# A change to a kernel

A Trainium2 kernel in raw Bass. Each change is traced through the code before it is run; then its result is given, and at the end why.

## The inputs

From the reference program:

~~~python
D_MODEL = 1024
BATCH = 1
SEQ = 512
DEPTH = 1
N_HEADS = 8
N_KV_GROUPS = 2
GROUP_SIZE = N_HEADS // N_KV_GROUPS
HEAD_DIM = 64
NSA_WIDTH = N_HEADS * HEAD_DIM
KV_WIDTH = N_KV_GROUPS * HEAD_DIM
CMP_STRIDE = 16
CMP_BLOCK = 2 * CMP_STRIDE
CMP_HIDDEN = 256
SEL_BLOCK = 64
SEL_PER_CMP = SEL_BLOCK // CMP_STRIDE
N_SELECT = 16
WINDOW = 512
Q_BLOCK = 128
LRU_WIDTH = 512
LRU_BLOCKS = 8
LRU_BLOCK_DIM = LRU_WIDTH // LRU_BLOCKS
CONV_WIDTH = 4
LRU_C = 8.0
N_BUCKETS = 32
MAX_DISTANCE = 128
N_BRANCHES = 2
EPS = 1e-6
NEG = -1e30
FORCE_SCORE = 1e9
IN_SIZES = (NSA_WIDTH, 6 * KV_WIDTH, NSA_WIDTH, 3 * N_HEADS, LRU_WIDTH, LRU_WIDTH, N_BRANCHES * D_MODEL)
D_IN = NSA_WIDTH + 6 * KV_WIDTH + NSA_WIDTH + 3 * N_HEADS + LRU_WIDTH + LRU_WIDTH + N_BRANCHES * D_MODEL
M_HEADS = 4
M_HEAD_DIM = 128
M_WIDTH = M_HEADS * M_HEAD_DIM
CHUNK = 64
D_HEADS = 4
D_HEAD_DIM = 64
D_V_DIM = 2 * D_HEAD_DIM
D_WIDTH = D_HEADS * D_V_DIM
ROPE_THETA = 500000.0
ROPE_DIM = D_HEAD_DIM // 4
def setup_inputs(seed=0):
    out = dict(first_inputs(seed))
    for name, value in second_inputs(seed + 1).items():
        if name != "x":
            out[name + "_2"] = value
    return out
def setup_inputs(seed=0):
    import zlib
    import numpy as np
    out = dict(_drawn_inputs(seed))
    spreads = {}
    factors = {'q_norm_gain': 7.312,
     'k_norm_gain': 5.484,
     'cmp_b1': 7.085,
     'lru_ba': 8.0,
     'lru_bx': 8.0,
     'norm1_w_2': 6.824,
     'b_igate_2': 64.0,
     'conv_b_2': 57.942,
     'mlstm_norm_w_2': 5.03,
     'q_norm_w_2': 8.0,
     'k_norm_w_2': 8.0,
     'lam_q1_2': 64.0,
     'lam_k1_2': 64.0,
     'lam_q2_2': 8.0,
     'lam_k2_2': 8.0,
     'subln_w_2': 4.897,
     'norm2_w_2': 2.866,
     'b_rg_2': 6.79,
     'b_re_2': 5.318}
    for name, (base, spread) in spreads.items():
        noise = np.random.default_rng([zlib.crc32(name.encode()), seed]).standard_normal(out[name].shape)
        drawn = base * np.exp(spread * noise) if base else spread * noise
        out[name] = __import__('jax').numpy.asarray(drawn.astype(out[name].dtype))
    for name, factor in factors.items():
        out[name] = (out[name] * factor).astype(out[name].dtype)
    return out
~~~

## The kernel

This version passes the check below. Parts that the changes do not touch are left out, as marked.

~~~python
import numpy as np
import concourse.bass as bass
from concourse import mybir
F32 = mybir.dt.float32
I32 = mybir.dt.int32
U32 = mybir.dt.uint32
ALU = mybir.AluOpType
ACT = mybir.ActivationFunctionType
AX = mybir.AxisListType
S, D = 512, 1024
NT = 4
NEG = -1e30
# ... lines 13 to 64 left out
    def __init__(self, sem, step=1):
        self.sem, self.step, self.n, self.values = sem, step, 0, {}
    def up(self, *name):
        self.n += self.step
        self.values[name] = self.n
        return self.sem, self.step
    def at(self, *name):
        return self.sem, self.values.get(name, 0)
# ... lines 73 to 75 left out
        self.free, self.filled = (free, n), (full, 1)
        self.full, self.read, self.out = (full, n + 1), (free, 1), (free, n + 1)
# ... lines 78 to 84 left out
    def take(self, lo, hi, *name):
        i = self.turn.get((lo, hi), lo)
        self.turn[lo, hi] = lo + (i + 1 - lo) % (hi - lo)
        u = self.uses[name] = Use(self.aps[i], self.fulls[i], self.frees[i], self.n[i])
        self.n[i] += 1
        return u
    def use(self, *name):
        return self.uses.get(name) or Use(self.aps[0], self.fulls[0], self.frees[0], 0)
# ... lines 93 to 95 left out
    def wait_ge(self, sem, value):
        if self.seen.get(str(sem), 0) < value:
            self.e.wait_ge(sem, value)
            self.seen[str(sem)] = value
# ... lines 100 to 102 left out
    def take(self, *a, **k):
        return self
# ... lines 105 to 114 left out
def build(nc, A, out, CD, COFF, CSMALL):
    counts = []
    def sig(*names, step=1):
        made = [Count(nc.alloc_semaphore(n), step) for n in names]
        counts.extend(made)
        return made if len(made) > 1 else made[0]
# ... lines 121 to 123 left out
    X = sbuf("X", NT * D)
    HT = sbuf("HT", 8 * S)
# ... lines 126 to 132 left out
    B = Banks([nc.alloc_psum_tensor(f"PS{i}", [128, 512], F32).ap() for i in range(8)],
              [nc.alloc_semaphore(f"bank{i}_full") for i in range(8)],
              [nc.alloc_semaphore(f"bank{i}_free") for i in range(8)])
# ... lines 136 to 144 left out
    xs = X.rearrange("p (i d) -> p i d", i=NT)
    hT = HT.rearrange("p (c t) -> p c t", c=8)
    ident, ones = k("ident"), k("ones")
    eps, one = k("eps"), k("one")
    def tile(i):
        return slice(i * 128, (i + 1) * 128)
    def wv(slot, kc, nw):
        return W[slot][:, 0:kc * nw].rearrange("p (c n) -> p c n", c=kc)
    def wsrc(w, n0, nw):
        return w.rearrange("(c p) n -> p c n", p=128)[:, :, n0:n0 + nw]
# ... lines 155 to 168 left out
    HS, HR = small(48), small(48)
# ... lines 170 to 173 left out
    KCT = small(31)
# ... lines 175 to 181 left out
    CSM, SC = small(8), small(248)
    NMASK = SC[:, 0:128]
    scv = SC.rearrange("p (h c) -> p h c", h=8)
# ... lines 185 to 212 left out
    QT = area(2048).rearrange("p (c t) -> p c t", c=4)
# ... lines 214 to 218 left out
    BC = area(4 * 248).rearrange("p (i h c) -> p i h c", i=4, h=8)
# ... lines 220 to 237 left out
    YT = QT
# ... lines 239 to 244 left out
    w1in, w2in = A["w_in"], A["w_in_2"][0]
# ... lines 246 to 284 left out
    half_t = [hT[:, 4 * a:4 * a + 4, 256 * b:256 * b + 256] for a in range(2) for b in range(2)]
# ... lines 286 to 336 left out
    x_in = sig(*[f"x{i}_in" for i in range(NT)], step=16)
# ... lines 338 to 343 left out
    ring = sig(*[f"ring{i}_in" for i in range(4)], step=16)
# ... lines 345 to 348 left out
    part_in = sig("ada_half0_in", "ada_half1_in", step=16)
    b1_in = sig("b1_in", step=16)
# ... lines 351 to 356 stand in the diff
    lru_act, lru_dve, gate_act = sig("lru_act", "lru_dve", "gate_act")
    sel_act, sel_dve = sig("sel_act", "sel_dve")
# ... lines 359 to 370 left out
    dmax_dve, dexp_act, diff_dve, hd_act = sig("dmax_dve", "dexp_act", "diff_dve", "hd_act")
    om_act, om_dve = sig("om_act", "om_dve")
# ... lines 373 to 379 stand in the diff
    def act_loads(act, wa):
        act.dma_start(K[:, 0:129], CD[:, 0:129]).then_inc(*consts_in.up())
# ... lines 382 to 421 left out
    def pe_norm(pe, wp):
        u = B.take(0, 8, "gain")
# ... lines 424 to 435 stand in the diff
            wp.wait_ge(*u.free)
            wp.wait_ge(*norm_dve.at("xn", i))
# ... lines 438 to 440 left out
    def act_norm(act, wa):
        def turned(i):
            u = B.use("xT", i, 1)
            wa.wait_ge(*B.use("gain").out)
            wa.wait_ge(*u.full)
# ... lines 446 to 451 stand in the diff
            wa.wait_ge(*norm_act.at("sum", i))
            wa.wait_ge(*consts_in.at())
            act.activation(RS[:, i:i + 1], SS[:, i:i + 1], ACT.Sqrt, bias=eps, scale=1.0 / D).then_inc(*norm_act.up("root", i))
            if i:
# ... lines 456 to 461 stand in the diff
        dve.tensor_copy(NGC, u.ap[:, 0:8]).then_inc(*u.read)
        def turned(i):
            u = B.use("xT", i, 0)
            wd.wait_ge(*B.use("gain").out)
            wd.wait_ge(*u.full)
            dve.tensor_tensor(hT[:, 0:4, tile(i)], u.ap.rearrange("p (c t) -> p c t", c=4), fv(NGC[:, 0:1], [[1, 4], [0, 128]]),
                              ALU.mult).then_inc(*u.read)
        for i in range(NT):
            wd.wait_ge(*norm_act.at("root", i))
            dve.reciprocal(RS[:, i:i + 1], RS[:, i:i + 1]).then_inc(*norm_dve.up("rs", i))
            wd.wait_ge(*norm_dve.at("rs", i))
            dve.tensor_scalar(xn1[:, i, :], xs[:, i, :], RS[:, i:i + 1], None, ALU.mult).then_inc(*norm_dve.up("xn", i))
# ... lines 474 to 482 stand in the diff
    def pe_line(pe, wp, lines):
        for j in lines:
            u = B.take(0, 8, "line", j)
            wp.wait_ge(*u.free)
            wp.wait_ge(*line_in.at())
            wp.wait_ge(*ones_set.at())
            pe.matmul(u.ap[0:8, :], REL[0:33, :], LM[0:33, j * 512:(j + 1) * 512], start=True, stop=True).then_inc(*u.filled)
    def dve_line(dve, wd, lines):
        for j in lines:
            u = B.use("line", j)
            wd.wait_ge(*u.full)
            dve.tensor_copy(LINE[0:8, j * 512:(j + 1) * 512], u.ap[0:8, :]).then_inc(*u.read)
# ... lines 495 to 504 left out
    def pe_bias(pe, wp):
# ... lines 506 to 511 left out
        for i in range(NT):
            u = B.take(0, 8, "bc", i)
# ... lines 514 to 517 left out
    def pe_cols(pe, wp):
        u = B.take(0, 8, "cols")
        wp.wait_ge(*u.free)
        wp.wait_ge(*rows_in.at())
        pe.transpose(u.ap[:, 0:nA], ROWA[0:nA, :], ident[0:nA, 0:nA])
        pe.transpose(u.ap[:, 128:128 + nB], ROWB[0:nB, :], ident[0:nB, 0:nB]).then_inc(*u.filled)
    def act_bias(act, wa):
# ... lines 525 to 529 left out
        for i in range(NT):
            u = B.use("bc", i)
            wa.wait_ge(*u.full)
            act.activation(BC[:, i].rearrange("p h c -> p (h c)"), u.ap[:, 0:248], ACT.Copy).then_inc(*u.read)
    def dve_cols(dve, wd):
        wd.wait_ge(*more_in.at())
        u = B.use("cols")
        wd.wait_ge(*u.full)
# ... lines 538 to 544 stand in the diff
        sp.dma_start(wv(2, 8, 512), wsrc(w1in, 1816, 512)).then_inc(*ring[2].up("u"))
    def pe_tokens(pe, wp, name, slot, nw, tiles=range(NT)):
        for i in tiles:
            u = B.take(0, 8, name, i)
            wp.wait_ge(*u.free)
            wp.wait_ge(*ring[slot].at(name))
            wait_hT(wp, i)
# ... lines 552 to 563 stand in the diff
            u = B.use("q", i)
            wa.wait_ge(*u.full)
            wa.wait_ge(*B.use("bc", 3).full)
            act.activation(QR[:, i, :].rearrange("p (r g d) -> p g r d", r=4, g=2),
                           u.ap.rearrange("p (g r d) -> p g r d", g=2, r=4), ACT.Copy).then_inc(*u.read)
    def act_kw(act, wa, tiles):
        for i in tiles:
            u = B.use("kw", i)
            wa.wait_ge(*u.full)
            act.activation(KV[:, i, 256:512], u.ap[:, 0:256], ACT.Copy)
            act.activation(SG[:, i, :], u.ap[:, 256:280], ACT.Copy).then_inc(*u.read)
    def act_headnorm(act, wa):
# ... lines 576 to 578 left out
        wa.wait_ge(*B.use("kw", 3).out)
# ... lines 580 to 584 left out
        act.activation(HR, HS, ACT.Sqrt, bias=eps, scale=1.0 / 64).then_inc(*hn_act.up("root"))
    def dve_headnorm(dve, wd):
        wd.wait_ge(*hn_act.at("q"))
        dve.tensor_reduce(HS[:, 0:32], SQ.rearrange("p (n d) -> p n d", d=64), AX.X, ALU.add)
        for j in range(2):
            wd.wait_ge(*hn_act.at("k", j))
            dve.tensor_reduce(HS[:, 32 + 8 * j:40 + 8 * j], GBC[:, 512 * j:512 * j + 512].rearrange("p (n d) -> p n d", d=64),
                              AX.X, ALU.add).then_inc(*hn_dve.up("sum", j))
        wd.wait_ge(*hn_act.at("root"))
# ... lines 594 to 609 left out
    def pe_u(pe, wp, ms):
        for m in ms:
# ... lines 612 to 614 left out
            for c in range(8):
                t = pe.matmul(u.ap, wv(2, 8, 512)[:, c, tile(m)], hT[:, c, :], start=c == 0, stop=c == 7)
# ... lines 617 to 624 left out
    def dve_clear(dve, wd):
        wd.wait_ge(*B.use("xT", 3, 1).out)
# ... lines 627 to 642 left out
    def pe_blocks(pe, wp):
        for kk in range(2):
            for g in range(2):
                u = B.take(0, 8, "st", kk, g)
                wp.wait_ge(*u.free)
                wp.wait_ge(*B.use("kv", 3).out)
# ... lines 649 to 666 left out
    def dve_st(dve, wd):
        wd.wait_ge(*B.use("cols").out)
        for kk in range(2):
            dve.memset(ST[kk][:, :, 62:64], 0.0).then_inc(*hn_dve.up("pad", kk))
            for g in range(2):
                u = B.use("st", kk, g)
                wd.wait_ge(*u.full)
                for h in range(2):
                    pr = slice(64 * h, 64 * h + 64)
                    t = dve.tensor_tensor(ST[kk][pr, :, g * 31:(g + 1) * 31], fv(u.ap[pr, h:h + 1], [[2, 16], [16, 31]]),
                                          fv(ca["pe"][pr, 16 * kk:16 * kk + 1], [[1, 16], [0, 31]]), ALU.add)
                t.then_inc(*u.read)
    def act_turns(act, wa):
        wa.wait_ge(*hn_dve.at("qg"))
        wa.wait_ge(*ada_dve.at(EARLY - 1, 7))
        for r in range(4):
            u = B.use("qT", r)
            wa.wait_ge(*u.full)
            act.activation(QT[:, r, :], u.ap, ACT.Identity, scale=QG).then_inc(*u.read)
# ... lines 686 to 698 left out
    def sp_cmp(sp, ws):
        for kk in range(2):
            if kk:
                sp_early(sp, ws, range(0, 5))
            ws.wait_ge(*B.use(("kv", "q")[kk], 3).full)
# ... lines 704 to 752 left out
    def act_cmp(act, wa):
# ... lines 754 to 756 left out
        act.activation(CR[0:31, :], CS[0:31, :], ACT.Sqrt, bias=eps[0:31], scale=1.0 / 64).then_inc(*cmp_act.up("root"))
    def dve_cmp(dve, wd):
# ... lines 759 to 764 left out
        wd.wait_ge(*cmp_act.at("root"))
# ... lines 766 to 781 left out
    def act_gates(act, wa):
        u = B.use("kcT")
        wa.wait_ge(*u.full)
        act.activation(KCT, u.ap[:, 0:31], ACT.Identity, scale=ca["kg"][:, 0:1]).then_inc(*u.read)
# ... lines 786 to 792 left out
        wa.wait_ge(*B.use("kw", 3).out)
# ... lines 794 to 799 left out
    def act_scalars(act, wa):
        wa.wait_ge(*B.use("cols").out)
        act.activation(L1, ca["lam"], ACT.Exp, scale=-1.0).then_inc(*spl_act.up("exp"))
        wa.wait_ge(*spl_dve.at("one"))
        act.activation(L3, L2, ACT.Ln).then_inc(*spl_act.up("ln"))
        wa.wait_ge(*rope_dve.at("angle"))
        act.activation(SIN, RD, ACT.Sin).then_inc(*rope_act.up("sin"))
        act.activation(SH, RD, ACT.Sin, scale=0.5).then_inc(*rope_act.up("half"))
        wa.wait_ge(*rope_dve.at("dots"))
        act.activation(LV[0:1, 0:2], LV[0:1, 0:2], ACT.Exp).then_inc(*rope_act.up("lam"))
    def dve_scalars(dve, wd):
# ... lines 811 to 847 left out
        turn("lv", dve.tensor_tensor(LV[0:1, 2:3], LV[0:1, 1:2], LV[0:1, 0:1], ALU.subtract))
# ... lines 849 to 854 left out
    ATT_PARTS = 16
# ... lines 856 to 858 left out
    def sp_attention(sp, ws):
        sp_early(sp, ws, range(5, EARLY))
        ws.wait_ge(*B.use("kw", 3).full)
        for r in range(4):
            for g in range(2):
                n = 128 * r + 64 * g
                sp.dma_start(wv(3, 8, 512)[:, :, n:n + 64],
                             wsrc(w1in, 1280 + 256 * g + 64 * r, 64)).then_inc(*ring[3].up("gn"))
        ws.wait_ge(*B.use("hid").full)
        sp.dma_start(wv(1, 8, 512), wsrc(w1in, 2328, 512)).then_inc(*ring[1].up("gl"))
        ws.wait_ge(*B.use("u", 3).full)
        sp.dma_start(wv(2, 8, 512), wsrc(w1in, 2840, 512)).then_inc(*ring[2].up("ga", 0))
        ws.wait_ge(*B.use("gn", 3).full)
        sp.dma_start(wv(3, 8, 512), wsrc(w1in, 3352, 512)).then_inc(*ring[3].up("ga", 1))
    def pe_gate(pe, wp, name, slot, m, quarter):
# ... lines 874 to 877 left out
        w = wv(slot, 8, 512)
        for c in (2 * quarter, 2 * quarter + 1):
            t = pe.matmul(u.ap, w[:, c, tile(m)], hT[:, c, :], start=c == 0, stop=c == 7)
        if quarter == 3:
            t.then_inc(*u.filled)
    def pe_compressed(pe, wp, i, x):
# ... lines 884 to 898 stand in the diff
            wp.wait_ge(*sel_dve.at("p", i))
            for h4 in range(4):
                t = pe.transpose(u.ap[0:31, tile(h4)], scv[:, 4 * (ph - 3) + h4, :], ident)
            t.then_inc(*u.filled)
    def pe_values(pe, wp, p):
# ... lines 904 to 909 left out
        if p % 8 == 4:
            wp.wait_ge(*B.use("ct", i, 1).out)
            wp.wait_ge(*B.use("cmp", 1).out)
            for g in range(2):
                gr = slice(64 * g, 64 * g + 64)
                pe.matmul(u.ap[gr, :], VC[0:31, gr], PCT[g][0:31, :], start=False, stop=False)
        for j in range(i + 1):
            for g in range(2):
                gr = slice(64 * g, 64 * g + 64)
# ... lines 919 to 922 left out
    def pe_ada(pe, wp, p):
        kind, quarter = divmod(PARTS[p], 4)
        a = ada_sum(p)
        u = B.take(0, 8, "ada", p) if p < EARLY else B.take(6, 7, "ada", p) if p < ATT_PARTS else B.take(6, 8, "ada", p)
        wp.wait_ge(*u.free)
        wp.wait_ge(*ada_dve.at(p, 7))
        if kind in (2, 5):
            wp.wait_ge(*bars_dve.at(p))
            pe.matmul(u.ap[:, 0:256], ones, a, start=True, stop=True).then_inc(*u.filled)
        else:
            for j in range(2):
                t = pe.matmul(u.ap[:, j:j + 1], a[:, tile(j)], ones[:, 0:1], start=True, stop=True)
            t.then_inc(*u.filled)
    PARTS = [nb for kind in (0, 1, 3, 4, 2, 5) for nb in range(4 * kind, 4 * kind + 4)]
    def pe_attention(pe, wp):
        for step in range(STEPS):
            p, r = ada_at(step)
            if r == 2 and EARLY < p <= ATT_PARTS:
                pe_ada(pe, wp, p - 1)
# ... lines 942 to 949 left out
            if step < NU and step % 2 == 0:
# ... lines 951 to 956 left out
                for g in range(2):
                    gr = slice(64 * g, 64 * g + 64)
                    pe.matmul(u[g].ap[:, 0:n], QT[gr, r, tile(i)], KT[gr, br, 0:n], start=True, stop=True).then_inc(*u[g].filled)
# ... lines 960 to 980 left out
    def act_lru(act, wa, step):
# ... lines 982 to 989 left out
        if step == 12:
            wa.wait_ge(*lru_dve.at("t", 3))
            act.activation(glf, glf, ACT.Sqrt, scale=2.0).then_inc(*lru_act.up("root"))
# ... lines 993 to 995 left out
    def dve_lru(dve, wd, step):
# ... lines 997 to 1009 left out
        if 13 <= step < 17:
# ... lines 1011 to 1014 left out
            wd.wait_ge(*lru_act.at("root"))
# ... lines 1016 to 1043 left out
            act.activation((IG1, RG)[half][:, x // 4, :], u.ap, ACT.Copy).then_inc(*u.read)
    def dve_compressed(dve, wd, i, x):
# ... lines 1046 to 1059 stand in the diff
            wd.wait_ge(*sel_dve.at("max", i))
            dve.tensor_tensor(scv, scv, fv(CSM, [[1, 8], [0, 31]]), ALU.subtract).then_inc(*sel_dve.up("sub", i))
        if ph == 2:
            wd.wait_ge(*sel_act.at("exp", i))
            dve.tensor_reduce(CSM, scv, AX.X, ALU.add).then_inc(*sel_dve.up("sum", i))
# ... lines 1065 to 1069 left out
            dve.tensor_tensor(scv, scv, fv(k("maskc")[:, i * 31:i * 31 + 1], [[0, 8], [1, 31]]), ALU.mult).then_inc(*sel_dve.up("mask", i))
            wd.wait_ge(*sel_dve.at("mask", i))
            dve.tensor_tensor(scv, scv, fv(CSM, [[1, 8], [0, 31]]), ALU.mult).then_inc(*sel_dve.up("p", i))
    def act_compressed(act, wa, i, x):
        ph = x - 4
        if i == NT:
            return
        if ph == 1:
            wa.wait_ge(*sel_dve.at("sub", i))
            act.activation(SC, SC, ACT.Exp, scale=-1.0).then_inc(*sel_act.up("exp", i))
        if 2 < ph < 5:
            u = B.use("ct", i, ph - 3)
            wa.wait_ge(*u.full)
            wa.wait_ge(*(av_pe.at(8 * i - 4) if i else B.use("hid").full))
            act.activation(PCT[ph - 3][0:31, :], u.ap[0:31, :], ACT.Copy).then_inc(*u.read)
    def act_attention(act, wa):
        for step in range(STEPS):
# ... lines 1087 to 1110 left out
    def pool_attention(pool, wg):
        wada = A["w_ada_2"][0].rearrange("(c p) n -> p c n", p=128)
        for step in range(NU + 2):
            p, half = divmod(step - 34, 4)
            p += EARLY
            if EARLY <= p < ATT_PARTS and half in (0, 2):
# ... lines 1117 to 1125 left out
    EADA = [glf.rearrange("p (c n) -> p c n", c=8), QT.rearrange("p c t -> p (c t)").rearrange("p (c n) -> p c n", c=8)]
    EACC = KT.rearrange("p b t -> p (b t)")
    def ada_sum(p):
        if p < EARLY:
            return EACC[:, 256 * (p % 4):256 * (p % 4) + 256]
        return ACC[p % 2] if p < ATT_PARTS else (ACC + [TY[:, 0:256]])[(p - ATT_PARTS + 2) % 3]
    def dve_ada(dve, wd, p, lo, hi):
        a = ada_sum(p)
        s = ada_stage(p)
        wt = EADA[p % 2] if p < EARLY else STAGE[s].rearrange("p (c n) -> p c n", c=8)
        for c in range(lo, hi):
            if p < EARLY:
                wd.wait_ge(*early_ada_in[p % 2].at(p))
            elif c % 4 == 0:
                wd.wait_ge(*(part_in[c // 4].at(p) if p < ATT_PARTS else stage_in[s].at(p)))
            if c == 0:
                if p < 4:
                    wd.wait_ge(*B.use("xT", 3, 1).full)
                elif p < EARLY:
                    wd.wait_ge(*B.use("ada", p - 4).full)
                elif p < EARLY + 2:
                    wd.wait_ge(*av_pe.at(12))
                elif p == ATT_PARTS:
                    wd.wait_ge(*B.use("acc", 3).full)
                else:
                    wd.wait_ge(*B.use("ada", p - 2 if p < ATT_PARTS else p - 3).full)
                dve.tensor_scalar(a, wt[:, 0, :], ca["c2"][:, 0:1], None, ALU.mult).then_inc(*ada_dve.up(p, 0))
            else:
                wd.wait_ge(*ada_dve.at(p, c - 1))
                dve.scalar_tensor_tensor(out=a, in0=wt[:, c, :], scalar=ca["c2"][:, c:c + 1], in1=a,
                                         op0=ALU.mult, op1=ALU.add).then_inc(*ada_dve.up(p, c))
        kind, quarter = divmod(PARTS[p], 4)
        if hi == 8 and kind in (2, 5):
            r = slice(32 * (kind // 3), 32 * (kind // 3) + 1)
            wd.wait_ge(*bars_in.at())
            wd.wait_ge(*ada_dve.at(p, 7))
            dve.tensor_tensor(a[r, :], a[r, :], BAR[r, 256 * quarter:256 * quarter + 256], ALU.add).then_inc(*bars_dve.up(p))
    def ada_stage(p):
        return 0 if p < ATT_PARTS else 2 + p % 2
    def dve_mod(dve, wd, p):
        kind, quarter = divmod(PARTS[p], 4)
        u = B.use("ada", p)
        if kind in (2, 5):
            o0 = (kind // 3) * 1024 + quarter * 256
            wd.wait_ge(*sg_act.at("ga", 0))
            wd.wait_ge(*u.full)
            dve.tensor_copy(GBC[:, o0:o0 + 256], u.ap[:, 0:256]).then_inc(*u.read)
        else:
            kx = {0: 0, 1: 1, 3: 2, 4: 3}[kind]
            wd.wait_ge(*u.full)
            dve.tensor_tensor(MODC[:, kx, 2 * quarter:2 * quarter + 2], u.ap[:, 0:2], cb["bada"][:, 2 * PARTS[p]:2 * PARTS[p] + 2],
                              ALU.add).then_inc(*u.read)
    def dve_attention(dve, wd):
        for step in range(STEPS):
            p, r = ada_at(step)
            if r == 3 and EARLY < p <= ATT_PARTS:
                dve_mod(dve, wd, p - 1)
            if EARLY <= p < ATT_PARTS:
                dve_ada(dve, wd, p, 2 * r, 2 * r + 2)
# ... lines 1185 to 1230 left out
    def sp_merge1(sp, ws):
        wada = A["w_ada_2"][0].rearrange("(c p) n -> p c n", p=128)
        ws.wait_ge(*lru_dve.at("t", 3))
        for g in range(2):
            sp.dma_start(wv(0, 4, 1024)[64 * g:64 * g + 64],
                         A["w_proj_a"][256 * g:256 * g + 256, :].rearrange("(r d) n -> d r n", d=64)).then_inc(*ring[0].up("pa"))
        ws.wait_ge(*B.use("gl", 3).full)
        sp.dma_start(wv(1, 4, 1024), wsrc(A["w_proj_b"], 0, 1024)).then_inc(*ring[1].up("pb"))
        for half in range(2):
            ws.wait_ge(*B.use(("ga0", "ga1")[half], 3).full)
            sp.dma_start(wv(2 + half, 8, 512), wsrc(w1in, 3864 + 512 * half, 512)).then_inc(*ring[2 + half].up("gb", half))
        for p in range(ATT_PARTS, 24):
            s = ada_stage(p)
            if p == ATT_PARTS:
                ws.wait_ge(*B.use("acc", 3).full)
            elif p == ATT_PARTS + 1:
                ws.wait_ge(*gate7_pool.at("S", 4))
                ws.wait_ge(*B.use("g7", 2, 1).full)
                sp.dma_start(wv(2, 8, 512), wsrc(A["w_out"], 0, 512)).then_inc(*ring[2].up("wo", 0))
# ... lines 1250 to 1254 left out
            if p == ATT_PARTS + 1:
                ws.wait_ge(*B.use("g7", 4, 1).full)
                sp.dma_start(wv(3, 8, 512), wsrc(A["w_out"], 512, 512)).then_inc(*ring[3].up("wo", 1))
                for i in range(NT):
                    sp.dma_start(xs[:, i, :], A["x"][0, tile(i), :]).then_inc(*x_again[i].up())
    def pool_gate7(pool, wg):
# ... lines 1261 to 1263 left out
        wg.wait_ge(*B.use("xT", 3, 0).out)
        wg.wait_ge(*B.use("xT", 3, 1).out)
        b11, b12, b21, b22 = half_t
        for i, (a, b) in enumerate(((b12, b11), (b22, TS[0]), (b22, b12), (b21, TS[1]))):
            step(("T", i + 1), pool.tensor_tensor(TS[i], a, b, ALU.subtract))
    def pool_gate7_weights(pool, wg):
# ... lines 1270 to 1274 left out
        wg.wait_ge(*ring[2].at("gb", 0))
        wg.wait_ge(*ring[3].at("gb", 1))
        wg.wait_ge(*max_dve.at("max", NU - 1))
        step(("S", 1), pool.tensor_tensor(s1, a21, a22, ALU.add))
        wg.wait_ge(*ada_dve.at(ATT_PARTS - 1, 7))
        step(("S", 2), pool.tensor_tensor(s2, s1, a11, ALU.subtract))
        step(("S", 3), pool.tensor_tensor(a21, a11, a21, ALU.subtract))
        wg.wait_ge(*B.use("acc", 3).out)
        step(("S", 4), pool.tensor_tensor(s4, a12, s2, ALU.subtract))
    def half_rows(slot):
        w = wv(slot, 8, 512)
        return w[:, 0:4, :], w[:, 4:8, :]
    def pe_gate7(pe, wp, x, pair):
# ... lines 1288 to 1290 left out
        s, t, lo, hi = {1: (a11, b11, 0, 2), 2: (a12, b21, 2 + 5 * pair, 3 + 5 * pair), 6: (s2, TS[1], 3, 5), 5: (s1, TS[0], 0, 6),
                        7: (a21, TS[2], 0, 6), 4: (a22, TS[3], 0, 6), 3: (s4, b22, 0, 6)}[x]
# ... lines 1293 to 1299 stand in the diff
            wp.wait_ge(*gate7_pool.at("S", {6: 2, 5: 1, 3: 4, 7: 3}[x]))
        for h in range(2):
            for c in range(4):
                m = pe.matmul(u.ap[:, 256 * h:256 * h + 256], s[:, c, tile(2 * pair + h)], t[:, c, :], start=c == 0, stop=c == 3)
        m.then_inc(*u.filled)
# ... lines 1305 to 1318 stand in the diff
            wp.wait_ge(*ring[1].at("pb"))
            wp.wait_ge(*lru_dve.at("y", 3))
            for c in range(4):
                t = pe.matmul(u.ap, wv(1, 4, 1024)[:, c, tile(m)], UC[:, c, :], start=c == 0, stop=c == 3)
            t.then_inc(*u.filled)
            if n in ADA_B:
                pe_ada(pe, wp, ADA_B[n])
        for m in range(8):
# ... lines 1327 to 1330 left out
            for c in range(4):
                t = pe.matmul(u.ap, wv(0, 4, 1024)[:, c, tile(m)], YT[:, c, :], start=c == 0, stop=c == 3)
            t.then_inc(*u.filled)
            if m in ADA_A:
                pe_ada(pe, wp, ADA_A[m])
    def act_merge1(act, wa):
# ... lines 1337 to 1340 left out
        def gate(a, b, pair):
            v = quarters[2 * a + b][:, 2 * pair:2 * pair + 2]
            act.activation(v, v, ACT.Sigmoid).then_inc(*sg_act.up("gb", a, b, pair))
# ... lines 1344 to 1366 left out
    def dve_gate7(dve, wd, x):
        c11, c12, c21, c22 = quarters
        for pair in range(2):
            r = slice(2 * pair, 2 * pair + 2)
# ... lines 1371 to 1394 left out
    def dve_merge1(dve, wd):
        dve_gate7(dve, wd, 6)
        dve_gate7(dve, wd, 2)
        dve_mod(dve, wd, ATT_PARTS - 1)
        dve_gate7(dve, wd, 5)
        dve_ada(dve, wd, 16, 0, 8)
# ... lines 1401 to 1407 stand in the diff
            wd.wait_ge(*u.full)
            for b in range(2):
                wd.wait_ge(*sg_act.at("gb", a, b, q // 2))
            dve.tensor_tensor(MT1[:, m, :], u.ap, MT1[:, m, :], ALU.mult).then_inc(*u.read)
            if n - 1 in ADA_B:
                dve_mod(dve, wd, ADA_B[n - 1])
            if n in CHAIN_B:
                dve_ada(dve, wd, CHAIN_B[n], 0, 8)
        for m in range(8):
# ... lines 1417 to 1420 left out
            g = (GL, RG)[half][:, mh, :]
            dve.tensor_tensor(g, u.ap, g, ALU.mult).then_inc(*u.read)
# ... lines 1423 to 1428 stand in the diff
                dve_ada(dve, wd, CHAIN_A[m], 0, 8)
        for kx, nm in ((1, "n1"), (3, "n2")):
# ... lines 1431 to 1442 left out
    def act_out(act, wa, name, xn, i, summed):
        wa.wait_ge(*summed)
        act.activation(xn[:, i, :], xs[:, i, :], ACT.Square, accum_out=SS[:, i:i + 1]).then_inc(*on_act.up(name, "sum", i))
        wa.wait_ge(*on_act.at(name, "sum", i))
        act.activation(RS[:, i:i + 1], SS[:, i:i + 1], ACT.Sqrt, bias=eps, scale=1.0 / D).then_inc(*on_act.up(name, "root", i))
    def act_turn_x(act, wa, name, kx, i):
# ... lines 1449 to 1451 left out
        for c4 in range(4):
            c = 4 + c4
            t = act.activation(hT[:, c, tile(i)], u.ap[:, tile(c4)], ACT.Identity,
                               scale=MODC[:, kx + 1, c:c + 1], bias=MODC[:, kx, c:c + 1])
        t.then_inc(*u.read)
    def dve_norm_x(dve, wd, name, xn, i):
        wd.wait_ge(*on_act.at(name, "root", i))
        dve.reciprocal(RS[:, i:i + 1], RS[:, i:i + 1]).then_inc(*on_dve.up(name, "rs", i))
        wd.wait_ge(*on_dve.at(name, "rs", i))
        dve.tensor_scalar(xn[:, i, :], xs[:, i, :], RS[:, i:i + 1], None, ALU.mult).then_inc(*on_dve.up(name, "xn", i))
    def dve_turn_x(dve, wd, name, kx, i):
# ... lines 1463 to 1465 left out
        for c4 in range(4):
            t = dve.tensor_scalar(hT[:, c4, tile(i)], u.ap[:, tile(c4)], MODC[:, kx + 1, c4:c4 + 1], MODC[:, kx, c4:c4 + 1],
                                  ALU.mult, ALU.add)
        t.then_inc(*u.read)
    def pool_out7(pool, wg):
# ... lines 1471 to 1480 left out
        step(("S", 2), pool.tensor_tensor(s2, s1, a11, ALU.subtract))
        wg.wait_ge(*B.use("g7", 3, 1).full)
        step(("S", 3), pool.tensor_tensor(a21, a11, a21, ALU.subtract))
        wg.wait_ge(*mt_dve.at("m", 3))
        step(("T", 1), pool.tensor_tensor(OT[0], b12, b11, ALU.subtract))
        wg.wait_ge(*mt_dve.at("m", 7))
        step(("T", 2), pool.tensor_tensor(OT[1], b22, OT[0], ALU.subtract))
        step(("T", 3), pool.tensor_tensor(OT[2], b22, b12, ALU.subtract))
        step(("T", 4), pool.tensor_tensor(OT[3], b21, OT[1], ALU.subtract))
        step(("S", 4), pool.tensor_tensor(s4, a12, s2, ALU.subtract))
        for j in range(2):
            wg.wait_ge(*x_again[2 + j].at())
            wg.wait_ge(*B.use("wo", 6, j).out)
            xv = xs[:, 2 + j, 0:512]
            step(("c12", j), pool.tensor_tensor(xv, xv, OU[0][:, j, :], ALU.add))
        for j in range(2):
            wg.wait_ge(*B.use("wo", 7, j).out)
            xv = xs[:, 2 + j, 512:1024]
# ... lines 1499 to 1544 left out
    def dve_out7(dve, wd, x, j):
        u = B.use("wo", x, j)
        x11, x12, x21, x22 = (xs[:, 2 * b + j, 512 * a:512 * a + 512] for a in range(2) for b in range(2))
# ... lines 1548 to 1590 left out
    def sp_block2(sp, ws):
        ws.wait_ge(*B.use("pa", 7).full)
        sp.dma_start(WIQ.rearrange("p (c n) -> p c n", c=8), wsrc(w2in, 2048, 520)).then_inc(*ring[0].up("qd"))
        ws.wait_ge(*B.use("wo", 2, 1).full)
        ws.wait_ge(*out7_pool.at("S", 4))
        sp.dma_start(wv(2, 8, 512), wsrc(w2in, 2568, 512)).then_inc(*ring[2].up("kd"))
        ws.wait_ge(*B.use("wo", 4, 1).full)
        sp.dma_start(wv(3, 8, 512), wsrc(w2in, 0, 512)).then_inc(*ring[3].up("cm0"))
# ... lines 1599 to 1602 left out
        sp.dma_start(wv(2, 8, 512), wsrc(w2in, 512, 512)).then_inc(*ring[2].up("cm1"))
        sp.dma_start(wv(1, 8, 512), wsrc(w2in, 1024, 512)).then_inc(*ring[1].up("va"))
        ws.wait_ge(*B.use("cm0", 4).full)
        sp.dma_start(wv(3, 8, 512), wsrc(w2in, 1536, 512)).then_inc(*ring[3].up("om"))
        ws.wait_ge(*B.use("cm1", 4).full)
        sp.dma_start(wv(2, 8, 512), wsrc(w2in, 3080, 512)).then_inc(*ring[2].up("vd"))
    def sp_spill(sp, ws, i):
        ws.wait_ge(*B.use("wo", 4 if i < 2 else 3, i % 2).out)
        sp.dma_start(xd[tile(i), :], xs[:, i, :]).then_inc(*x_spilled[i].up())
# ... lines 1612 to 1614 left out
    def half_w(slot):
        w = wv(slot, 8, 512)
# ... lines 1617 to 1715 left out
    def pe_tokens2(pe, wp, name, slot, i, lo=0, hi=8):
# ... lines 1717 to 1828 left out
    def act_root(act, wa, n):
        wa.wait_ge(*rot_dve.at("sum", n))
        act.activation(HR2, HS2, ACT.Sqrt, bias=eps, scale=1.0 / 64).then_inc(*rot_act.up("root", n))
# ... lines 1832 to 1834 left out
    def dve_rotate(dve, wd, n):
# ... lines 1836 to 1840 left out
        wd.wait_ge(*rot_act.at("root", n))
# ... lines 1842 to 1852 left out
    def dve_gates2(dve, wd):
# ... lines 1854 to 1857 left out
        dve.tensor_tensor(LF, TA, TB_, ALU.subtract).then_inc(*if_dve.up("lf"))
# ... lines 1859 to 1861 left out
        for j in range(4):
            cs = slice(128 * j, 512)
            if j:
                wd.wait_ge(*if_dve.at("ra", j - 1))
            dve.tensor_tensor_scan(CUM[:, cs], ONE4[:, cs], LF[:, cs], 0.0, ALU.mult, ALU.add).then_inc(*if_dve.up("cum", j))
            wd.wait_ge(*if_dve.at("cum", j))
            dve.tensor_tensor(CI[:, tile(j)], IG[:, tile(j)], CUM[:, tile(j)], ALU.subtract).then_inc(*if_dve.up("ci", j))
            dve.tensor_tensor(RA[j][0:4, cs], CUM[:, cs], MR[:, cs], ALU.subtract).then_inc(*if_dve.up("ra", j))
# ... lines 1870 to 2018 left out
    def act_om(act, wa, step):
        if step == 0:
            wa.wait_ge(*hm_act.at(3, 3))
            act.activation(HR3[:, 0:16], HS3[:, 0:16], ACT.Sqrt, bias=eps, scale=1.0 / 128).then_inc(*om_act.up("root"))
# ... lines 2023 to 2031 left out
    def dve_om_root(dve, wd):
        wd.wait_ge(*om_act.at("root"))
# ... lines 2034 to 2054 left out
    def pe_diff(pe, wp):
        for step in range(ND + 3):
            if step < ND:
                i, h = DUNITS[step]
                n = (i + 1) * 128
                for m in range(2):
                    pr = slice(64 * m, 64 * m + 64)
# ... lines 2062 to 2064 left out
                    pe.matmul(u.ap[:, 0:n], QDT[pr, h, tile(i)], KDT[pr, h, 0:n], start=True, stop=True).then_inc(*u.filled)
# ... lines 2066 to 2086 left out
        for step in range(ND + 3):
# ... lines 2088 to 2130 left out
        for step in range(ND + 3):
# ... lines 2132 to 2170 left out
    def sp_merge2(sp, ws):
        ws.wait_ge(*B.use("va", 4).full)
        ws.wait_ge(*qk_dve.at(7, 3))
        sp.dma_start(wv(0, 4, 1024), wsrc(A["w_br_m_2"][0], 0, 1024)).then_inc(*ring[0].up("pm"))
        sp.dma_start(wv(1, 4, 1024), wsrc(A["w_br_d_2"][0], 0, 1024)).then_inc(*ring[1].up("pd"))
        for part in range(4):
# ... lines 2177 to 2181 left out
            for n, g0 in enumerate((3592, 4616)):
                sp.dma_start(w[:, n], wsrc(w2in, g0 + 256 * part, 256)).then_inc(*ring[2 + part % 2].up("g2", part))
        for n in range(2):
            ws.wait_ge(*B.use("prod", 2 + n, 1, 4).full)
            if n:
                for i in range(NT):
                    ws.wait_ge(*x_spilled[i].at())
                    sp.dma_start(xs[:, i, :], xd[tile(i), :]).then_inc(*x_back[i].up())
            sp.dma_start(wv(2 + n, 8, 512), wsrc(A["w_out_2"][0], 512 * n, 512)).then_inc(*ring[2 + n].up("wo2", n))
# ... lines 2191 to 2514 left out
    def act_out2(act, wa):
        for i in range(NT):
            act_square(act, wa, i, 0)
        for i in range(NT):
# ... lines 2519 to 2525 left out
            act.activation(XN[:, i, :], xs[:, i, :], ACT.Copy, scale=RS[:, i:i + 1]).then_inc(*on_act.up("xn3", i))
# ... lines 2527 to 2622 left out
    def bc(a, n):
# ... lines 2624 to 2701 left out
    def sp_expert(sp, ws, m, halves=(0, 1)):
# ... lines 2703 to 2724 left out
    def sp_residual(sp, ws, half):
        ws.wait_ge(*res_dve.at(2 * half + 1, 1))
        sp.dma_start(out[0].rearrange("(i p) d -> p i d", p=128)[:, 2 * half:2 * half + 2],
                     xs[:, 2 * half:2 * half + 2]).then_inc(*x_out[half].up())
# ... lines 2729 to 2805 left out
    def pe_gate_up(pe, wp, e):
# ... lines 2807 to 2811 left out
        if e in (0, NP - 2, NP - 1):
            for n in range(2):
# ... lines 2814 to 2818 left out
                for c in range(8):
                    if c == 4:
                        wp.wait_ge(*B.use("xg", e, 1).out)
                    for half in range(2):
                        r = slice(64 * half, 64 * half + 64)
# ... lines 2824 to 2827 left out
        elif e < NP:
            wp.wait_ge(*exp_in[3 * e % NE].at(3 * e))
            wp.wait_ge(*exp_in[(3 * e + 1) % NE].at(3 * e + 1))
            for c in range(8):
                for half in range(2):
                    r = slice(64 * half, 64 * half + 64)
# ... lines 2834 to 2842 left out
    def pe_down(pe, wp, e):
        m = 3 * e + 2 if e < NP else 3 * NP + 2 * (e - NP) + 1
        for n in range(2):
# ... lines 2846 to 2849 left out
            for c in range(2):
                if e < NP:
                    for half in range(2):
                        r = slice(64 * half, 64 * half + 64)
# ... lines 2854 to 2938 left out
    def dve_further(dve, wd):
# ... lines 2940 to 2947 left out
        then("base", dve.tensor_tensor(BASE, XE, XT, ALU.subtract))
# ... lines 2949 to 3030 left out
            wg.wait_ge(*yo_out[n].at(NP - 2 + n))
# ... lines 3032 to 3048 stand in the diff
        pe_u(pe, wp, (0,))
        pe_turn_hidden(pe, wp)
        pe_ada(pe, wp, 6)
        pe_u(pe, wp, (1,))
        pe_cmp(pe, wp)
        pe_ada(pe, wp, 7)
# ... lines 3055 to 3071 left out
            pe_tiles(pe, wp, NP, NTILE)
    def scalar_program(act):
# ... lines 3074 to 3085 stand in the diff
        act_turn_hidden(act, wa)
        act_u(act, wa, (1,))
# ... lines 3088 to 3104 left out
            act_tiles(act, wa, NP, NTILE)
    def vector_program(dve):
# ... lines 3107 to 3115 stand in the diff
                dve_mod(dve, wd, p - 2)
        dve_headnorm(dve, wd)
        dve_ada(dve, wd, 7, 0, 8)
        dve_mod(dve, wd, 5)
        dve_conv(dve, wd, (0,))
        dve_mod(dve, wd, 6)
        dve_conv(dve, wd, (1,))
        dve_cmp(dve, wd)
        dve_mod(dve, wd, 7)
# ... lines 3125 to 3161 left out
def program(nc, shapes):
    table, off, n = constants()
    A = {}
    for name in NAMES:
        shape, dt = shapes[name]
        A[name] = nc.dram_tensor(f"in_{name}", shape, dt, kind="ExternalInput").ap()
# ... lines 3168 to 3183 left out
~~~

## The check

Each version is built for the chip and then run in the instruction-level simulator with its race detector on. The run must end, and the outputs must be finite and agree with the reference within bounds. A version can fail by a data race, a semaphore race, a deadlock, NaN or inf, wrong values, a read of memory that it has not written, or a refusal by the build. The simulator fills memory that was never written with NaN and refuses most reads of bytes that still belong to an earlier tile.

## Change 1, to the kernel above

~~~diff
--- before.py
+++ after.py
@@ -351,6 +351,7 @@
     stage_in = sig(*[f"stage{i}_in" for i in range(4)], step=16)
     xg_in = sig(*[f"xg{i}_in" for i in range(4)], step=16)
     yo_out = sig(*[f"yo{i}_out" for i in range(2)], step=16)
+    kv_late_in = sig("kv_second_half_in", step=16)
     ones_set, norm_act, norm_dve = sig("ones_set", "norm_act", "norm_dve")
     hn_act, hn_dve, conv_dve, cmp_act, cmp_dve = sig("hn_act", "hn_dve", "conv_dve", "cmp_act", "cmp_dve")
     spl_act, spl_dve, rope_act, rope_dve = sig("spl_act", "spl_dve", "rope_act", "rope_dve")
@@ -373,7 +374,12 @@
     rt_act, rt_dve = sig("rt_act", "rt_dve")
     moe_act, more_dve, first_pe = sig("moe_act", "more_dve", "first_gates_pe")
     def sp_x(sp, ws):
-        for i in range(NT):
+        for i in range(2):
+            sp.dma_start(xs[:, i, :], A["x"][0, tile(i), :]).then_inc(*x_in[i].up())
+        w = wv(0, 8, 512)
+        sp.dma_start(w[:, 0:4], wsrc(w1in, 512, 512)[:, 0:4]).then_inc(*ring[0].up("kv"))
+        sp.dma_start(w[:, 4:8], wsrc(w1in, 512, 512)[:, 4:8]).then_inc(*kv_late_in.up())
+        for i in range(2, NT):
             sp.dma_start(xs[:, i, :], A["x"][0, tile(i), :]).then_inc(*x_in[i].up())
         sp.dma_start(MISC[:, 0:256], CD[:, CSMALL + 2048:CSMALL + 2304]).then_inc(*more_in.up())
         sp.dma_start(K[:, 129:CSMALL], CD[:, 129:CSMALL]).then_inc(*more_in.up())
@@ -424,12 +430,24 @@
         wp.wait_ge(*gain_in.at())
         wp.wait_ge(*consts_in.at())
         pe.transpose(u.ap[:, 0:8], NG[0:8, :], ident[0:8, 0:8]).then_inc(*u.filled)
-        pe_line(pe, wp, (0, 1))
         pe_xT(pe, wp, 0)
         pe_xT(pe, wp, 1)
-        pe_line(pe, wp, (2, 3))
+        pe_line(pe, wp, range(4))
+        pe_kv(pe, wp, (0,))
         pe_xT(pe, wp, 2)
         pe_xT(pe, wp, 3)
+        pe_cols(pe, wp)
+    def pe_kv(pe, wp, tiles):
+        w = wv(0, 8, 512)
+        for i in tiles:
+            u = B.take(0, 8, "kv", i)
+            wp.wait_ge(*u.free)
+            for c in range(8):
+                if c % 4 == 0:
+                    wp.wait_ge(*(kv_late_in.at() if c else ring[0].at("kv")))
+                    wp.wait_ge(*B.use("xT", i, c // 4).out)
+                t = pe.matmul(u.ap, hT[:, c, tile(i)], w[:, c, :], start=c == 0, stop=c == 7)
+            t.then_inc(*u.filled)
     def pe_xT(pe, wp, i):
         for q in range(2):
             u = B.take(0, 8, "xT", i, q)
@@ -446,6 +464,8 @@
             for c4 in range(4):
                 t = act.activation(hT[:, 4 + c4, tile(i)], u.ap[:, tile(c4)], ACT.Identity, scale=NGC[:, 4 + c4:5 + c4])
             t.then_inc(*u.read)
+        wa.wait_ge(*ones_set.at("root"))
+        act.activation(HS[:, 1:2], HS[:, 0:1], ACT.Sqrt)
         for i in range(NT):
             wa.wait_ge(*x_in[i].at())
             act.activation(xn1[:, i, :], xs[:, i, :], ACT.Square, accum_out=SS[:, i:i + 1]).then_inc(*norm_act.up("sum", i))
@@ -456,6 +476,7 @@
                 turned(i - 1)
         turned(3)
     def dve_norm(dve, wd):
+        dve.memset(HS[:, 0:1], 1.0).then_inc(*ones_set.up("root"))
         dve.memset(REL[32:33, :], 1.0).then_inc(*ones_set.up())
         u = B.use("gain")
         wd.wait_ge(*u.full)
@@ -474,9 +495,8 @@
             if i:
                 turned(i - 1)
             if i == 1:
-                dve_line(dve, wd, (0, 1))
+                dve_line(dve, wd, range(4))
         turned(3)
-        dve_line(dve, wd, (2, 3))
     def wait_hT(w, i):
         w.wait_ge(*B.use("xT", i, 0).out)
         w.wait_ge(*B.use("xT", i, 1).out)
@@ -538,7 +558,6 @@
         dve.tensor_copy(COLA[:, 0:nA], u.ap[:, 0:nA])
         dve.tensor_copy(COLB[:, 0:nB], u.ap[:, 128:128 + nB]).then_inc(*u.read)
     def sp_kvq(sp, ws):
-        sp.dma_start(wv(0, 8, 512), wsrc(w1in, 512, 512)).then_inc(*ring[0].up("kv"))
         sp.dma_start(wv(3, 8, 280)[:, :, 0:256], wsrc(w1in, 1024, 256)).then_inc(*ring[3].up("kw"))
         sp.dma_start(wv(3, 8, 280)[:, :, 256:280], wsrc(w1in, 1792, 24)).then_inc(*ring[3].up("kw"))
         sp.dma_start(wv(1, 8, 512), wsrc(w1in, 0, 512)).then_inc(*ring[1].up("q"))
@@ -552,12 +571,11 @@
             for c in range(8):
                 t = pe.matmul(u.ap[:, 0:nw], hT[:, c, tile(i)], wv(slot, 8, nw)[:, c, :], start=c == 0, stop=c == 7)
             t.then_inc(*u.filled)
-    def act_kv(act, wa):
-        for i in range(NT):
+    def act_kv(act, wa, tiles):
+        for i in tiles:
             u = B.use("kv", i)
             wa.wait_ge(*u.full)
             act.activation(KVD[:, i], fv(u.ap, [[64, 4], [0, 2], [1, 64]]), ACT.Copy)
-            wa.wait_ge(*B.use("xT", 3, 0).out)
             act.activation(KV[:, i, 0:256], u.ap[:, 256:512], ACT.Copy).then_inc(*u.read)
     def act_q(act, wa):
         for i in range(NT):
@@ -884,15 +902,18 @@
         ph = x - 4
         if i == NT:
             return
-        if 0 <= ph < 2:
-            pr = slice(64 * ph, 64 * ph + 64)
-            u = B.take(6, 7, "cs", i, ph)
-            wp.wait_ge(*u.free)
+        if ph == 0:
+            u = [B.take(6, 7, "cs", i, 0), B.take(0, 3, "cs", i, 1)]
+            wp.wait_ge(*u[0].free)
+            wp.wait_ge(*u[1].free)
             wp.wait_ge(*B.use("qT", 3).out)
             wp.wait_ge(*B.use("kcT").out)
             for r in range(4):
-                t = pe.matmul(u.ap[:, r * 31:(r + 1) * 31], QT[pr, r, tile(i)], KCT[pr, :], start=True, stop=True)
-            t.then_inc(*u.filled)
+                for g in range(2):
+                    pr = slice(64 * g, 64 * g + 64)
+                    t = pe.matmul(u[g].ap[:, r * 31:(r + 1) * 31], QT[pr, r, tile(i)], KCT[pr, :], start=True, stop=True)
+                    if r == 3:
+                        t.then_inc(*u[g].filled)
         elif 2 < ph < 5:
             u = B.take(6, 7, "ct", i, ph - 3)
             wp.wait_ge(*u.free)
@@ -1046,14 +1067,15 @@
         ph = x - 4
         if i == NT:
             return
-        if 0 <= ph < 2:
-            u = B.use("cs", i, ph)
-            if i:
-                wd.wait_ge(*B.use("ct", i - 1, 1).full)
-            wd.wait_ge(*B.use("bc", 3).out)
-            wd.wait_ge(*u.full)
-            dve.tensor_tensor(scv[:, 4 * ph:4 * ph + 4], u.ap[:, 0:124].rearrange("p (h c) -> p h c", h=4),
-                              BC[:, i, 4 * ph:4 * ph + 4], ALU.subtract).then_inc(*u.read)
+        if ph == 0:
+            for g in range(2):
+                u = B.use("cs", i, g)
+                if i:
+                    wd.wait_ge(*B.use("ct", i - 1, 1).full)
+                wd.wait_ge(*B.use("bc", 3).out)
+                wd.wait_ge(*u.full)
+                dve.tensor_tensor(scv[:, 4 * g:4 * g + 4], u.ap[:, 0:124].rearrange("p (h c) -> p h c", h=4),
+                                  BC[:, i, 4 * g:4 * g + 4], ALU.subtract).then_inc(*u.read)
         if ph == 1:
             wd.wait_ge(*B.use("cs", i, 1).out)
             dve.tensor_reduce(CSM, scv, AX.X, ALU.min).then_inc(*sel_dve.up("max", i))
@@ -1293,7 +1315,8 @@
         u = B.take(lo, hi, "g7", x, pair)
         wp.wait_ge(*u.free)
         wp.wait_ge(*ring[2].at("gb", 0))
-        wp.wait_ge(*ring[3].at("gb", 1))
+        if x == 4:
+            wp.wait_ge(*ring[3].at("gb", 1))
         if x in (6, 5, 7, 4):
             wp.wait_ge(*gate7_pool.at("T", {5: 1, 6: 2, 7: 3, 4: 4}[x]))
         if x in (6, 5, 3, 7):
@@ -1305,14 +1328,14 @@
     def pair_of(u):
         return u.ap.rearrange("p (m t) -> p m t", m=2)
     ORDER_B = (4, 5, 6, 7, 0, 1, 2, 3)
-    CHAIN_B, CHAIN_A = {0: 18, 2: 19, 4: 20, 6: 21}, {0: 22, 2: 23}
-    ADA_B, ADA_A = {0: 16, 1: 17, 2: 18, 4: 19, 6: 20}, {0: 21, 2: 22, 4: 23}
+    CHAIN_B, CHAIN_A = {0: 19, 3: 20, 6: 21}, {1: 22, 3: 23}
+    ADA_B, ADA_A = {1: 18, 4: 19, 7: 20}, {2: 21, 4: 22, 6: 23}
     def pe_merge1(pe, wp):
         for x in (6, 5, 7, 4, 3):
             for pair in range(2):
                 pe_gate7(pe, wp, x, pair)
-            if x == 6:
-                pe_ada(pe, wp, ATT_PARTS - 1)
+            if x in (6, 4, 3):
+                pe_ada(pe, wp, {6: 15, 4: 16, 3: 17}[x])
         for n, m in enumerate(ORDER_B):
             u = B.take(0, 6, "pb", m)
             wp.wait_ge(*u.free)
@@ -1401,7 +1424,10 @@
         dve_gate7(dve, wd, 7)
         dve_gate7(dve, wd, 4)
         dve_ada(dve, wd, 17, 0, 8)
+        dve_mod(dve, wd, 16)
         dve_gate7(dve, wd, 3)
+        dve_ada(dve, wd, 18, 0, 8)
+        dve_mod(dve, wd, 17)
         for n, m in enumerate(ORDER_B):
             a, q = divmod(m, 4)
             u = B.use("pb", m)
@@ -1423,6 +1449,8 @@
             wd.wait_ge(*u.out)
             wd.wait_ge(*B.use("pb", m).out)
             dve.tensor_tensor(MT1[:, m, :], MT1[:, m, :], g, ALU.add).then_inc(*mt_dve.up("m", m))
+            if m == 0:
+                dve_mod(dve, wd, ADA_B[7])
             if m - 1 in ADA_A:
                 dve_mod(dve, wd, ADA_A[m - 1])
             if m in CHAIN_A:
@@ -3032,17 +3060,17 @@
     def tensor_program(pe):
         wp = Waits(pe)
         pe_norm(pe, wp)
-        pe_tokens(pe, wp, "kv", 0, 512)
-        pe_tokens(pe, wp, "kw", 3, 280, (0,))
-        pe_cols(pe, wp)
+        pe_kv(pe, wp, (1, 2, 3))
+        pe_tokens(pe, wp, "kw", 3, 280, (0, 1))
         pe_blocks(pe, wp)
         pe_bias(pe, wp)
         pe_tokens(pe, wp, "q", 1, 512, (0, 1, 2))
         pe_ada(pe, wp, 0)
         pe_tokens(pe, wp, "q", 1, 512, (3,))
-        for i in (1, 2, 3):
+        for i in (1, 2):
             pe_ada(pe, wp, i)
-            pe_tokens(pe, wp, "kw", 3, 280, (i,))
+            pe_tokens(pe, wp, "kw", 3, 280, (i + 1,))
+        pe_ada(pe, wp, 3)
         pe_ada(pe, wp, 4)
         pe_hidden(pe, wp)
         pe_ada(pe, wp, 5)
@@ -3074,12 +3102,13 @@
         wa = Waits(act)
         act_loads(act, wa)
         act_norm(act, wa)
-        act_kv(act, wa)
-        act_kw(act, wa, (0,))
+        act_kv(act, wa, (0,))
+        act_scalars(act, wa)
+        act_kv(act, wa, (1, 2, 3))
+        act_kw(act, wa, (0, 1))
         act_bias(act, wa)
-        act_scalars(act, wa)
         act_q(act, wa)
-        act_kw(act, wa, (1, 2, 3))
+        act_kw(act, wa, (2, 3))
         act_headnorm(act, wa)
         act_hidden(act, wa)
         act_u(act, wa, (0,))
@@ -3107,9 +3136,9 @@
         wd = Waits(dve)
         dve_norm(dve, wd)
         dve_cols(dve, wd)
-        dve_st(dve, wd)
         dve_scalars(dve, wd)
         dve_clear(dve, wd)
+        dve_st(dve, wd)
         for p in range(7):
             dve_ada(dve, wd, p, 0, 8)
             if p > 1:
~~~

### Trace

**Step 1. The diff, hunk by hunk.**
- New semaphore `kv_late_in`, step 16.
- `sp_x`: x0, x1, then the kv weights in two halves into slot 0 (`ring[0]` and `kv_late_in`), then x2, x3.
- `pe_norm`: xT0, xT1, lines 0-3, kv0, xT2, xT3, cols. New `pe_kv` with half-wise waits.
- `act_norm`: a Sqrt of `HS[:, 0:1]` into `HS[:, 1:2]`. `dve_norm`: memset of `HS[:, 0:1]` with `ones_set.up("root")`.
- `dve_norm`: lines 0-3 all read at i == 1.
- `sp_kvq`: kv load removed. `act_kv`: takes tiles, loses the wait on `xT 3 0` out.
- `pe_compressed`/`dve_compressed`: both groups at ph 0, group 1 in `B.take(0, 3)`.
- `pe_gate7`: wait on `ring[3]` "gb",1 only for x == 4.
- Merge 1: new places for ada parts 16 to 23 and their mods.
- The tensor, scalar and vector programs: reordered.

**Step 2. kv weights.** `ring[0].up("kv")` gives 16 and `kv_late_in.up()` gives 16. Each semaphore has one DMA in flight. At c=0 PE waits `ring[0]` >= 16 and xT i,0 out (hT chunks 0-3); at c=4 it waits `kv_late_in` >= 16 and xT i,1 out (chunks 4-7). Does `w[:, 0:4]` cover what c=0..3 reads? Yes. Later loads into slot 0 are partly unprinted; `sp_cmp` waits "kv",3 full, and PE reaches that only after both weight waits.

**Step 3. Banks in the opening.** Takes over (0,8): gain 0, xT0 1,2, xT1 3,4, lines 5,6,7,0, kv0 1, xT2 2,3, xT3 4,5, cols 6, kv1 7, kv2 0, kv3 1, kw0 2, kw1 3, st 4-7. If `pe_bias` takes only its bc banks, these are 0-3, q0-2 are 4-6, ada0 7, q3 0, ada1 1, kw2 2, ada2 3, kw3 4, ada3 5, ada4 6. Line 3 needs gain read, which is DVE's first read. kv0 needs bank 1, read by DVE `turned(0)` before the lines. xT2 needs bank 2 (ACT `turned(0)`) and bank 3 (DVE `turned(1)`). DVE writes xn 2 before `turned(1)`, so PE can proceed. xT3,1 needs bank 5, line 0, read at i == 1.

Could DVE at i == 1 block on line 3 while PE waits on DVE? PE needs xn 0 and xn 1, the gain read and the REL memset, all done by DVE by then, plus `line_in`, already needed for the first lines before. No cycle. kv3 needs kv0 read, and `act_kv(0)` follows `act_norm` directly.

**Step 4. act_scalars between kv0 and kv1.** It waits cols out, then `spl_dve`, `rope_dve`. DVE runs norm, cols, scalars. If `dve_st` still came before scalars, it would wait for st, which needs kv3 out, which needs ACT past scalars: a cycle. The diff moves `dve_st` after `dve_scalars` and `dve_clear`. PE issues cols before kv1. The cycle is absent on the printed lines; part of `dve_scalars` is not printed.

**Step 5. Waits lost with the moves.** `dve_scalars` and `dve_clear` no longer follow the st wait. If they write space that held xn1, is PE done reading? cols full comes after xT3 on the PE queue, where matmuls complete in order, so `wd.wait_ge(*u.full)` in `dve_cols` covers it; `dve_clear` also waits xT 3,1 out.

`act_kv` loses `xT 3 0` out. kv0 full no longer implies the xT3 transposes, but ACT has run `turned(3)`, which waits xT 3,1 full, and so xn1 is read. The remaining unordered DVE work is `turned(2)` and `turned(3)`: they read banks 2 and 4 and NGC and write hT tiles 2 and 3. The areas of KV and KVD are left out, so a residual doubt stays.

**Step 6. HS and ones_set.** "root" is 1 and the REL memset 2, both DVE in queue order; `ones_set.at()` now yields 2, so PE still waits for REL. ACT reads column 0 only after the memset. DVE overwrites HS in `dve_headnorm` after `hn_act` "q", a later ACT completion. Sqrt over a written 1.0 is finite and legal. Nobody reads column 1 before then.

**Step 7. Compressed scores.** Group 0 uses partitions 0-63 and group 1 64-127 of QT and KCT, hence different row tiles. The Trainium skill's PSUM page says two TensorE writes from different row tiles of one tiling mode in one bank and quadrant at the same time collide. Here u[0] is bank 6 and u[1] one of 0-2, so they differ. `r == 3` increments each bank's last matmul. Four disjoint column ranges with start=True do not accumulate, so cleared bits harm nothing. DVE writes scv 0:4 and 4:8 after ct i-1,1 full, and reduces after cs i,1 out; the DVE's in-order queue covers the first half. Does a third take stall the score rotation? The score takes are not printed; cs i,1 is read by DVE in ph 0 with waits only on earlier PE work, so no cycle is visible.

**Step 8. gate7 wait.** Slot 2 holds a11, a12; slot 3 holds a21, a22, consistent with `wo` 0 overwriting slot 2 after S4 and g7 2,1. x = 1, 2 read slot 2 only. x = 6, 5, 3, 7 wait on Pool results, and Pool waited `ring[3]` "gb",1 before S1. x = 4 reads raw a22 and keeps the wait. Closed.

**Step 9. Ada chain.** Sum buffers by (p-14)%3: 16→2, 17→0, 18→1, 19→2, 20→0, 21→1, 22→2, 23→0. DVE: ada16, g7 7, g7 4, ada17, mod16, g7 3, ada18, mod17. PE: g7 4, ada16, g7 3, ada17. mod16 needs PE ada16, which follows g7 4 and needs nothing later from DVE. ada18 needs stage 2 loaded; SP passes g7 4,1 full first, which PE reaches without it. Then ada19 at n=0 (ada16 full), ada20 at n=3 (ada17 full), ada21 at n=6 (ada18 full, PE n=1), ada22 at m=1 (ada19 full, PE n=4), ada23 at m=3 (ada20 full, PE n=7). Mods: 18 at n=2, 19 at n=5, 20 at m=0, 21 at m=3, 22 at m=5, 23 at m=7. Every part is modded once. PE's ada22 needs the bank of ada20, released at m=0.

Does mod16 stop on `sg_act` "ga",0? It now stands before gate7 3 on DVE. If ACT did that sigmoid only after gates that need gate7 3, it would hang. The ACT lines are left out, so this stays open, not shown as a fault.

**Step 10. Weighing.** No printed line leads to a failure. The riskiest points are mod16 before gate7 3, whose ACT side is unseen, and `act_kv` without its wait, closed for xn1 by ACT's own `wa.wait_ge(*u.full)` on xT 3,1 in `turned(3)`. The visible cycle risk over `dve_st` is removed by its move. The forecast is a pass.

Verdict before the run: it passes the check (chance of passing: 77 in 100).

### Result

The version passed the check.

## Why change 1 passed

A near version deadlocked:

~~~text
DeadlockException: Deadlock detected!
simulate(): machine quiescent with 21 timeline(s) still parked — deadlock:
  core 0 I-1520: parked on SemWait { wait: SyncWait { sync_type: semaphore, id: 114, ant_name: Some("bank6_free"), wait_mode: sem_ge_imm, wait_value: Some(32), wait_reg: None }, receive_overhead_ns: 12 }
  core 0 I-4948: parked on SemWait { wait: SyncWait { sync_type: semaphore, id: 199, ant_name: Some("mt_dve"), wait_mode: sem_ge_imm, wait_value: Some(8), wait_reg: None }, receive_overhead_ns: 4 }
[cut]
~~~

From that version to this one:

~~~diff
--- before.py
+++ after.py
@@ -1450,4 +1450,6 @@
             wd.wait_ge(*B.use("pb", m).out)
             dve.tensor_tensor(MT1[:, m, :], MT1[:, m, :], g, ALU.add).then_inc(*mt_dve.up("m", m))
+            if m == 0:
+                dve_mod(dve, wd, ADA_B[7])
             if m - 1 in ADA_A:
                 dve_mod(dve, wd, ADA_A[m - 1])
~~~

The easiest place to break is the bookkeeping for part 20. `ADA_B` now holds `7: 20`, but the B loop in `dve_merge1` reads a part's bank only under `if n - 1 in ADA_B`, and n ends at 7, so keys stop at 6. Key 7 is never reached there. The added `if m == 0:` with `dve_mod(dve, wd, ADA_B[7])` makes that read and its `u.read` increment.

Parts 16 to 23 take banks with `B.take(6, 8, "ada", p)`, alternately, so part 22 reuses the bank of part 20. PE takes it after "pa" 4. DVE releases part 20 at m = 0. Of PE's later work that needs nothing past "pa" 0 and PE's part 20, both earlier on the PE queue than part 22; `dve_mod` also waits `sg_act` "ga", 0.

Without the two lines, PE stops at part 22. The message shows a wait on `bank6_free` for 32, likely this one. "pa" 5 is then never computed, DVE stops before `mt_dve.up("m", 5)`, and a wait for `mt_dve` 8, the eighth of its increments, stays parked. Part 20 is of kind 5, so its 256 columns of GBC, from 1024 on, would also never be written.

The deciding rule comes from the code: a bank taken twice needs exactly one release in between. The near run shows that a missing release stalls the machine. How a chip would run this version is not run.

The trace in hindsight. The forecast was right. Step 9 decided it: it recounts "20 at m=0", "Every part is modded once", and ties part 22's bank to part 20's release; the near deadlock matches that. Step 7 has one false phrase: cs i,1 is read "with waits only on earlier PE work". DVE also waits `wd.wait_ge(*B.use("bc", 3).out)`, which is ACT's read.

The pass settles for the simulator the doubts left open in steps 4, 5 and 9: the unseen part of `dve_scalars`, the placement of KV and KVD, and mod16's wait on `sg_act` "ga", 0 before gate7 3. Step 3's later banks assumed an unprinted part of `pe_bias`, and step 9's stage 2 load rests partly on left-out lines of `sp_merge1`. Step 10 named other risks than part 20 as the riskiest.

To carry over. When a schedule table gains an entry at the last loop index and the consumer looks up `n - 1`, check that the last entry is still consumed, and that its bank is released before the next take of that bank.
